# A change to a kernel

A Trainium2 kernel in raw Bass. Each change is traced through the code before it is run; then its result is given, and at the end why.

## The inputs

From the reference program:

~~~python
D_MODEL = 1024
BATCH = 1
SEQ = 512
DEPTH = 1
DEC_BATCH = 1
DEC_SEQ = 64
PAST_LEN = 512
CHUNK = 64
EPS = 1e-6
MIX_W = D_MODEL
SSD_W = MIX_W // 2
S5_W = MIX_W - SSD_W
SSD_HEAD_DIM = 64
SSD_HEADS = SSD_W // SSD_HEAD_DIM
SSD_GROUPS = 2
SSD_STATE = 128
CONV_K = 4
CONV_CH = SSD_W + 2 * SSD_GROUPS * SSD_STATE
S5_GROUP_CH = 16
S5_GROUPS = S5_W // S5_GROUP_CH
S5_STATE = 64
N_PROJ = SSD_W + CONV_CH + SSD_HEADS + S5_W
MEM_LEN = 256
X_HEADS = 4
X_HEAD_DIM = D_MODEL // X_HEADS
N_EXPERT_GROUPS = 4
EXPERTS_PER_GROUP = 8
N_EXPERTS = N_EXPERT_GROUPS * EXPERTS_PER_GROUP
TOP_K_INNER = 2
EXPERT_FF = 256
kernel_name = "hymba_ssd_s5_memxattn_hmoe_stream_step"
~~~

The reference program's inputs, by name, type and shape:

~~~text
x_prompt: float32 [1, 512, 1024]
x_sample: float32 [1, 64, 1024]
cache_conv: float32 [1, 1, 3, 1024]
state_ssd: float32 [1, 1, 8, 64, 128]
state_s5_re: float32 [1, 1, 32, 64]
state_s5_im: float32 [1, 1, 32, 64]
cache_mem_k: float32 [1, 1, 256, 4, 256]
cache_mem_v: float32 [1, 1, 256, 4, 256]
mem_prompt: float32 [1, 256, 1024]
norm_mix: float32 [1, 1024]
w_in: float32 [1, 1024, 2056]
conv_w: float32 [1, 4, 1024]
conv_b: float32 [1, 1024]
dt_bias: float32 [1, 8]
a_log: float32 [1, 8]
d_skip: float32 [1, 8]
ssd_norm: float32 [1, 512]
s5_a_re: float32 [1, 32, 64]
s5_a_im: float32 [1, 32, 64]
s5_log_dt: float32 [1, 32]
s5_b_re: float32 [1, 32, 64, 16]
s5_b_im: float32 [1, 32, 64, 16]
s5_c_re: float32 [1, 32, 16, 64]
s5_c_im: float32 [1, 32, 16, 64]
s5_d: float32 [1, 32, 16]
s5_w_glu: float32 [1, 512, 512]
w_out: float32 [1, 1024, 1024]
norm_x: float32 [1, 1024]
norm_mem: float32 [1, 1024]
w_q: float32 [1, 1024, 1024]
w_k: float32 [1, 1024, 1024]
w_v: float32 [1, 1024, 1024]
w_o: float32 [1, 1024, 1024]
norm_ffn: float32 [1, 1024]
w_router_group: float32 [1, 1024, 4]
b_router_group: float32 [1, 4]
w_router_expert: float32 [1, 1024, 4, 8]
b_router_expert: float32 [1, 4, 8]
w_gate: float32 [1, 32, 1024, 256]
w_up: float32 [1, 32, 1024, 256]
w_down: float32 [1, 32, 256, 1024]
norm_final: float32 [1024]
~~~

## The kernel

This version passes the check below. Parts that the changes do not touch are left out, as marked.

~~~python
from contextlib import ExitStack
import concourse.bass as bass
from concourse import mybir
ALU = mybir.AluOpType
ACT = mybir.ActivationFunctionType
AX = mybir.AxisListType
F32 = mybir.dt.float32
I32 = mybir.dt.int32
U32 = mybir.dt.uint32
P = 128
D = 1024
KD = D // P
NP, NS = 512, 64
T = NP + NS
TOK = [(0, 128), (128, 128), (256, 128), (384, 128), (512, 64)]
NT = len(TOK)
# ... lines 17 to 19 left out
HEADS, HD, NST = 8, 64, 128
CONV_K, CONV_CH = 4, 1024
N_PROJ = 2056
COL_Z, COL_XBC, COL_DT, COL_U = 0, 512, 1536, 1544
GRP, GC, SN = 32, 16, 64
# ... lines 25 to 29 left out
NG, EG, NE, FF = 4, 8, 32, 256
CW = 256
SLOTS = 6
CONV_COLS = 3 + NP + 3 + NS
# ... lines 34 to 36 left out
CAP = 80
DEAL = 5 if CAP % 5 == 0 else 4
DB = 32
XS = 96
PASSES = -(-T // CAP)
SETS = 5
BODY = 4
SKIP = float(1 << 12)
# ... lines 45 to 53 left out
AS_GIVEN = ["x_prompt", "x_sample", "cache_mem_v", "norm_x", "norm_ffn", "norm_final", "w_gate", "w_up", "w_down"]
RETURNED = [("y_prompt", (1, NP, D)), ("y_sample", (1, NS, D)), ("conv", (P, 48)), ("ssd", (2, P, HEADS * HD)),
            ("s5", (P, 64)), ("mem_k", (P, KD * MEM)), ("mem_v", (MEM, D))]
def plan_psum():
    plan = []
    def add(stage, who, *index):
        plan.append((stage, index, who))
# ... lines 61 to 128 left out
    for h in range(2):
        add("hT", "act", NT - 1, h)
# ... lines 131 to 143 stand in the diff
        if n >= 1:
            add("pT", "act", n - 1)
# ... lines 146 to 149 left out
        for m, h in Q_FILL.get(n, ()):
            add("q", "act", m, h)
        if n >= O_STEP:
            o_tile(n - O_STEP)
    o_tile(NT - 1)
    add("route", "dve", NT - 2)
    for h in range(2):
        add("fT", "act", NT - 1, h)
# ... lines 158 to 163 stand in the diff
def build(nc, a, o):
    plan = plan_psum()
    job, rank, count = {}, {}, {"act": 0, "dve": 0}
    for j, (stage, index, who) in enumerate(plan):
        count[who] += 1
        job[(stage,) + index] = j
        rank[j] = (who, count[who])
# ... lines 171 to 174 left out
    with ExitStack() as ctx:
        def sb(name, shape, dt=F32):
            return ctx.enter_context(nc.sbuf_tensor(name, shape, dt))
        def sem(name):
            return ctx.enter_context(nc.semaphore(name))
# ... lines 180 to 182 left out
        gain = sb("gain_rows", [P, 2, D])
        conv = sb("conv_io", [P, 8 * CONV_COLS])
        reg_r = sb("region_r", [P, 4096])
        reg_t = sb("region_t", [P, 4096])
        reg_g = sb("region_g", [P, 4608])
        reg_u = sb("region_u", [P, 5120])
        rows = sb("row_stage", [P, 3, D])
        ident = sb("ident", [P, P])
        tri_le = sb("tri_le", [P, P])
# ... lines 192 to 200 stand in the diff
        b_rt = small_rows[:, 0:NG + NE]
        dt_b = small_rows[:, NG + NE:NG + NE + HEADS]
        a_lg = small_rows[:, NG + NE + HEADS:]
# ... lines 204 to 219 left out
        stat = sb("norm_stats", [P, 15, 18])
# ... lines 221 to 224 left out
        xT = act_a[:, :].rearrange("p (k t) -> p k t", k=KD)
# ... lines 226 to 257 left out
        SS = view(reg_r, 0, 2 * PAIRS, NJ + 1)
# ... lines 259 to 284 left out
        H = view(reg_u, 0, NT, D)
        xg = [view(reg_r, 1024 * i, D) for i in range(2)]
        yo = [view(reg_r, 2048 + 1024 * i, D) for i in range(2)]
        xgT = [view(reg_t, XS * KD * i, KD, XS) for i in range(2)]
        gact = [view(reg_t, 2 * XS * KD + 160 * i, 2, CAP) for i in range(2)]
        hid = [rows[:, 1, 160 * i:160 * i + 2 * CAP].rearrange("p (j l) -> p j l", j=2) for i in range(2)]
        class Home:
            def __init__(self, reg, first, end):
                self.reg, self.at, self.end = reg, first, end
            def take(self, *shape):
                n = 1
                for k in shape:
                    n *= k
                v = view(self.reg, self.at, *shape)
# ... lines 299 to 317 stand in the diff
        r_m1, r_m2 = best[:, :, 0:1], best[:, :, 1:2]
        best_at = sb("best_at", [P, 8], U32)
        best_pr = sb("best_priority", [P, 2])
        prio = lasting.take(NE)
        slot_id = lasting2.take(CAP)
        tok = [lasting2.take(NT, 2) for _ in range(2)]
# ... lines 324 to 334 left out
        filled = sem("psum_filled")
        emptied = {"act": sem("emptied_by_act"), "dve": sem("emptied_by_dve")}
# ... lines 337 to 341 left out
        s5_loaded, cols_loaded, small_loaded = sem("s5_loaded"), sem("columns_loaded"), sem("small_loaded")
        c_ready, x_summed, x_normed = sem("c_negated"), sem("x_squares_summed"), sem("x_normed")
        gained_dve, gained_act = sem("x_gained_by_dve"), sem("x_gained_by_act")
        f_squared, conv_kept = sem("last_rows_squared"), sem("last_conv_inputs_kept")
# ... lines 346 to 352 stand in the diff
        x_squared = sem("x_squared")
        small_done = sem("act_small_done")
# ... lines 355 to 372 left out
        f_stored = [sem(f"ffn_rows_stored{i}") for i in range(3)]
# ... lines 374 to 378 left out
        iota_ready, route_ask, route_done, ind_ready, flag_ready = [sem(n) for n in
            ("iota_ready", "route_exp_asked", "route_exp_done", "indicators_ready", "overflow_flag_ready")]
        table_step, oh_ready, slots_filled, idx_ready, pass_done = [sem(n) for n in
            ("table_step", "slot_onehots_ready", "slots_filled", "indices_ready", "pass_scattered")]
        gx_copied, gy_copied = sem("gather_index_copied"), sem("scatter_index_copied")
        gathered, scattered = [sem("gathered0"), sem("gathered1")], [sem("scattered0"), sem("scattered1")]
        turned_x, first_turned = sem("xg_turned"), sem("first_xg_other_half_turned")
        xT_act, xT_dve = sem("xgT_by_act"), sem("xgT_by_dve")
# ... lines 387 to 403 left out
        def wait_filled(eng, *key):
            eng.wait_ge(filled, job[key] + 1)
            return bank_of(*key)
        def wait_emptied(eng, *key):
            who, n = rank[job[key]]
            eng.wait_ge(emptied[who], n)
# ... lines 410 to 422 left out
        NORM_H, NORM_F, NORM_Y = 0, 5, 10
        LAST = NE // 2 - 1
# ... lines 425 to 462 left out
        def _(sp):
# ... lines 464 to 476 left out
            first = chunks[0].rearrange("p (k n) -> p k n", k=KD)
# ... lines 478 to 536 left out
            def sp_pass(p):
# ... lines 538 to 549 left out
                whole = (NE - 1 - SETS) // BODY
# ... lines 551 to 555 left out
            def rows_scattered(p):
                first = p * (LAST + 1)
# ... lines 558 to 586 left out
        def _(pool):
            n = [0]
            def step(ins):
                n[0] += 1
                return ins.then_inc(pstep, 1)
            def sync():
                pool.wait_ge(pstep, n[0])
# ... lines 594 to 663 left out
            for i in range(3):
                pool.wait_ge(f_stored[i], 16 * len(range(i, NT, 3)))
            def gather(n, i, p, reused=True):
                b, N = n % 2, NE * p + 2 * i + n
                if reused:
                    pool.wait_ge(turned_x, N - 1)
                    pool.wait_ge(xT_dve, N - 1)
                    pool.sem_inc(waits_done, 1)
                    pool.tensor_copy(cur_x[0:CAP, b:b + 1], idx_x[0:CAP, bass.ds(2 * i + n, 1)]).then_inc(gx_copied, 1)
                    pool.wait_ge(gx_copied, (NE - 2) * p + 2 * i + (n - 1))
                    pool.sem_inc(waits_done, 1)
                    rows_now = cur_x[0:CAP, b:b + 1]
                else:
                    rows_now = idx_x[0:CAP, n:n + 1]
                pool.indirect_dma_start(
                    out=xg[b][0:CAP], out_offset=None, in_=xf_dram[:, :],
                    in_offset=bass.IndirectOffsetOnAxis(ap=rows_now, axis=0),
                    bounds_check=T - 1, oob_is_err=False).then_inc(gathered[b], 16)
            def scatter(n, i, p, reused=True):
                b, N = n % 2, NE * p + 2 * i + n
                if reused:
                    pool.wait_ge(scattered[b], 16 * (NE // 2) * p + 16 * i + 16 * (n // 2))
                    pool.sem_inc(waits_done, 1)
# ... lines 687 to 690 left out
                pool.sem_inc(waits_done, 1)
# ... lines 692 to 694 left out
                    bounds_check=2 * T - 1, oob_is_err=False).then_inc(scattered[b], 16)
            def pool_pass(p):
# ... lines 697 to 704 stand in the diff
                with pool.Fori(0, (NE - 6) // 2) as i:
                    for n in range(3, 5):
                        gather(n + 3, i, p)
# ... lines 708 to 712 left out
                pool.sem_inc(pass_done, 1)
# ... lines 714 to 716 left out
        def _(pe):
            def claim(*key):
                j = job[key]
                if j >= 8:
                    who, m = rank[j - 8]
                    pe.wait_ge(emptied[who], m)
                return banks[j % 8]
            def turn(out, in_):
                m = in_.shape[0]
                return pe.transpose(out, in_, ident[0:m, 0:m])
            def turn_rows(stage, t, first, L):
                for h in range(2):
                    ps = claim(stage, t, h)
                    if h == 0:
                        pe.wait_ge(normed, first + t + 1)
                    for k in range(4):
                        kk = 4 * h + k
                        m = turn(ps[:, P * k:P * k + L], rows[0:L, t % 3, P * kk:P * (kk + 1)])
                    m.then_inc(filled, 1)
            pe.wait_ge(ident_ready, 1)
            def project_half(stage, c, mt, h, x, await_k=None):
# ... lines 738 to 750 left out
            def x_squares_total(h):
                ps = claim("xss", h)
                pe.wait_ge(x_summed, h + 1)
                pe.matmul(ps[:, 0:HALF], ones[:, :], squares[h][:, 0, :], start=True, stop=True).then_inc(filled, 1)
# ... lines 755 to 837 left out
            def y_blocks(i):
# ... lines 839 to 847 left out
                for qq in range(4):
                    q = 4 * i + qq
                    for ri in range(2):
                        for g2 in range(2):
                            half = slice(SN * g2, SN * (g2 + 1))
# ... lines 853 to 1071 left out
            def route_tile(t):
                t0, L = TOK[t]
                ps = claim("route", t)
                wait_emptied(pe, "fT", t, 1)
                for k in range(KD):
                    for half in range(L // HD):
                        m = pe.matmul(ps[HD * half:HD * (half + 1), 0:NG + NE],
                                      xT[:, k, t0 + HD * half:t0 + HD * (half + 1)], w_rt[:, k, :],
                                      start=(k == 0), stop=(k == KD - 1))
                m.then_inc(filled, 1)
            def rank_tile(t):
                L = TOK[t][1]
                ps = claim("rank", t)
                pe.wait_ge(ind_ready, t + 1)
# ... lines 1086 to 1108 stand in the diff
                scores(n)
                if n >= 1:
                    values(n - 1)
                for m, h in Q_FILL.get(n, ()):
                    wait_chunk(pe, CH_Q + m // 2)
                    project_half("q", CH_Q + m // 2, m, h, xT)
# ... lines 1115 to 1145 stand in the diff
            def turn_first(pp, p):
                turn_x(pp, 0)
                for k in range(4):
                    m = turn(banks[1][:, CAP * k:CAP * (k + 1)], xg[0][0:CAP, k::KD])
                m.then_inc(first_turned, 1)
            def gate_up(N, n, i, p, reused=True):
                s, b = set_of(n), n % 2
                gate, up = [w.rearrange("p (k n) -> p k n", k=KD) for w in WSET[s][0:2]]
                pe.wait_ge(xT_act, N + 1)
                pe.wait_ge(xT_dve, N + 1)
                if reused:
                    pe.wait_ge(hid_ready, N)
                for part, (w, done) in enumerate(((gate, gate_done), (up, gu_done))):
                    wait_expert_chunk(pe, part, n, i, p)
                    for j in range(2):
                        for k in range(KD):
                            for half in range(2):
                                cols = slice(HD * half, HD * (half + 1))
# ... lines 1164 to 1182 left out
            def pe_pass(p):
                again = not isinstance(p, int)
                N0 = NE * p
                if again:
                    pe.wait_ge(oh_ready, p + NT)
# ... lines 1188 to 1197 stand in the diff
                with pe.Fori(0, turns) as i:
                    for n in range(2, 2 + BODY):
                        turn_x(p * (NE // 2) + i * (BODY // 2) + n // 2, n % 2)
                        if n == 2:
                            down_rows(N0 + i * BODY + 1, BODY + 1, i - 1, p)
# ... lines 1203 to 1223 left out
        def _(act):
            act.dma_start(s5p[:, :, :].rearrange("p k q -> p (k q)"), a["s5_cols"]).then_inc(par_loaded, 16)
            act.dma_start(cols[:, :], a["cols"]).then_inc(cols_loaded, 16)
            act.dma_start(s5d[:, :], a["s5_d"]).then_inc(par_loaded, 16)
            def copy_out(dst, src, *key, scale=1.0, func=ACT.Copy):
                act.activation(dst, src, func, scale=scale).then_inc(emptied["act"], 1)
            def rstd(n):
                L = norm_len(n)
                act.wait_ge(ms_ready, n + 1)
                act.activation(stat[0:L, n, 16:17], stat[0:L, n, 15:16], ACT.Sqrt).then_inc(rstd_ready, 1)
            def turned(stage, t, dst, t0, L):
                for h in range(2):
                    ps = wait_filled(act, stage, t, h)
                    copy_out(dst[:, 4 * h:4 * h + 4, t0:t0 + L], ps[:, :].rearrange("p (k l) -> p k l", k=4)[:, :, 0:L])
# ... lines 1238 to 1372 left out
            def copy_keys(c):
                for half in range(2):
                    ps = wait_filled(act, "k_mem", c, half)
# ... lines 1376 to 1410 left out
            def probs(n):
# ... lines 1412 to 1420 left out
                m.then_inc(emptied["act"], 1)
            def o_tile(t):
                t0, L = TOK[t]
                if t < NT - 1:
                    rstd(NORM_F + t)
# ... lines 1426 to 1432 stand in the diff
                    act.wait_ge(f_squared, 1)
                    act.activation(stat[0:L, k, 15:16], stat[0:L, k, 14:15], ACT.Sqrt, scale=1.0 / D,
                                   bias=eps_col[0:L, :]).then_inc(rstd_ready, 1)
                act.wait_ge(normed, NORM_F + t + 1)
                act.dma_start(xf_dram[t0:t0 + L, :], rows[0:L, t % 3, :]).then_inc(f_stored[t % 3], 16)
            for n in range(2 * NT + 1):
# ... lines 1439 to 1450 left out
                    copy_q(m, h)
                if n > O_STEP:
# ... lines 1453 to 1460 stand in the diff
            def copy_x(pp, b):
                act.wait_ge(turned_x, 2 * pp + (b + 1))
                act.activation(xgT[b][:, 4:8, 0:CAP], banks[b][:, 0:4 * CAP].rearrange("p (k l) -> p k l", k=4), ACT.Copy)\
                    .then_inc(xT_act, 1)
            def act_expert(pp, b, last=False, reused=True):
                act.wait_ge(gate_done, 2 * pp + (b + 1))
# ... lines 1467 to 1470 left out
                act.wait_ge(dn_done, 4 * pp + (2 * b + 1))
                if reused:
                    act.wait_ge(scattered[b], 16 * pp)
                for blk in range(2):
                    act.activation(yo[b][DB * blk:DB * (blk + 1), 3 * CW:D], down_block(b, blk, 3), ACT.Copy)
                act.activation(yo[b][0:CAP, 0:512], banks[4 + 2 * b][0:CAP, :], ACT.Copy).then_inc(yo_act, 1)
# ... lines 1477 to 1483 stand in the diff
                    for b in range(2):
                        act_expert(first + i, b)
                for b in range(2):
                    act_expert(first + LAST, b, last=(b == 1))
            act.sem_inc(yo_act, 1)
            act_pass(0)
            overflow_passes(act, act_pass)
            for n, t in enumerate(LATE):
# ... lines 1492 to 1496 left out
                act.activation(stat[0:L, k, 15:16], stat[0:L, k, 14:15], ACT.Sqrt, scale=1.0 / D,
                               bias=eps_col[0:L, :]).then_inc(rstd_ready, 1)
        @block.vector
        def _(dve):
            n = [0]
            def step(ins):
                n[0] += 1
                return ins.then_inc(dstep, 1)
            def sync():
                dve.wait_ge(dstep, n[0])
            def link(ins):
                step(ins)
                sync()
            def tt(out, x, y, op=ALU.mult):
                return dve.tensor_tensor(out, x, y, op)
            def copy_out(dst, src):
                dve.tensor_copy(dst, src).then_inc(emptied["dve"], 1)
            def stats(k, x, L):
                for h in range(2):
                    step(dve.bn_stats(stat[0:L, k, 6 * h:6 * h + 6], x[:, 512 * h:512 * (h + 1)]))
                sync()
                link(dve.bn_aggr(stat[0:L, k, 12:14], stat[0:L, k, 0:12]))
                link(dve.scalar_tensor_tensor(stat[0:L, k, 14:15], stat[0:L, k, 12:13], stat[0:L, k, 12:13],
                                              stat[0:L, k, 13:14], ALU.mult, ALU.add))
                link(dve.tensor_scalar(stat[0:L, k, 17:18], stat[0:L, k, 14:15], EPS, None, ALU.add))
                dve.reciprocal(stat[0:L, k, 15:16], stat[0:L, k, 17:18]).then_inc(ms_ready, 1)
            def scale_rows(k, out, x, g, L):
                dve.wait_ge(rstd_ready, k + 1)
                dve.scalar_tensor_tensor(out, x, stat[0:L, k, 16:17], gain[0:L, g, :], ALU.mult, ALU.mult)\
                    .then_inc(normed, 1)
            def gain_x(h):
                dve.wait_ge(xT_loaded[2 * h], 16)
                for k in range(4):
                    dve.tensor_scalar(gained[h][:, k, :], xT[:, k, HALF * h:HALF * (h + 1)], vecT[:, k, 9:10], None,
                                      ALU.mult).then_inc(gained_dve, 1)
            def add_up(v, last):
                link(tt(v[:, 0:4], v[:, 0:4], v[:, 4:8], ALU.add))
                link(tt(v[:, 0:2], v[:, 0:2], v[:, 2:4], ALU.add))
                tt(v[:, 0], v[:, 0], v[:, 1], ALU.add).then_inc(last, 1)
# ... lines 1536 to 1642 left out
            for ri in range(2):
                for g2 in range(2):
                    half = slice(SN * g2, SN * (g2 + 1))
# ... lines 1646 to 1691 left out
            first = SS[:, :, 65:66].rearrange("p a o -> p (a o)")
# ... lines 1693 to 1812 left out
            for c, (t0, L) in enumerate(TOK):
# ... lines 1814 to 1817 left out
                if c > 0:
                    ps = wait_filled(dve, "yoff", c)
                    wait_emptied(dve, "cs", c)
                    tt(ac, ps[:, 0:4 * L].rearrange("p (i l) -> p i l", i=4), EC[b][:, :, 0:L])\
                        .then_inc(emptied["dve"], 1)
                    ps = wait_filled(dve, "ydiag", c)
                    wait_emptied(dve, "yoff", c)
                    tt(ac, ps[:, 0:4 * L].rearrange("p (i l) -> p i l", i=4), ac, ALU.add).then_inc(emptied["dve"], 1)
# ... lines 1826 to 1828 left out
                else:
                    ps = wait_filled(dve, "ydiag", c)
                    dve.wait_ge(xsd_ready, c + 1)
                    tt(ac, ps[:, 0:4 * L].rearrange("p (i l) -> p i l", i=4), xsd[b][:, :, 0:L], ALU.add)\
                        .then_inc(emptied["dve"], 1)
# ... lines 1834 to 1844 left out
                tt(st, st, ps[:, :], ALU.add).then_inc(emptied["dve"], 1)
# ... lines 1846 to 1848 left out
            dve.tensor_copy(sstat[0:NS, 0, 4:5], ps[0:NS, 4:5]).then_inc(emptied["dve"], 1)
# ... lines 1850 to 1852 left out
            dve.reciprocal(sstat[:, 2, :], sstat[:, 1, :]).then_inc(small_ask, 1)
            for half in range(2):
                ps = wait_filled(dve, "rbc", half)
# ... lines 1856 to 1859 left out
                ins.then_inc(emptied["dve"], 1)
            wait_emptied(dve, "rbc", 1)
            dve.tensor_copy(sstat[:, 1, :], sstat[:, 2, :]).then_inc(mix_done, 1)
            def residual(stage, first, turned, g, t):
                L = TOK[t][1]
                for h in range(2):
                    ps = wait_filled(dve, stage, t, h)
                    x = H[0:L, t, 512 * h:512 * (h + 1)]
# ... lines 1868 to 1883 stand in the diff
            for t in range(NT):
                residual("out", NORM_H, "hT", 0, t)
            def routing_constants():
# ... lines 1887 to 1889 left out
                step(dve.tensor_copy(slot_id, iot[:, 0:CAP]))
                for k in range(2):
# ... lines 1892 to 1908 stand in the diff
                w, top = r_w[0:L, 0:NG], r_top[0:L, 0:1]
                link(dve.scalar_tensor_tensor(w, lg_g[0:L, t, :], gm, prio[0:L, 0:NG], ALU.is_equal, ALU.mult))
                link(dve.tensor_reduce(top, w, AX.X, ALU.max))
                far = r_far[0:L, 0:NG]
                link(dve.tensor_scalar(far, w, top, FAR, ALU.not_equal, ALU.mult))
                wait_emptied(dve, "route", t)
                sel, prs = r_sel[0:L, :], best_pr[0:L, :]
                link(tt(sel.rearrange("p (g e) -> p g e", g=NG), lg_e[0:L, t, :].rearrange("p (g e) -> p g e", g=NG),
                        far.unsqueeze(2).to_broadcast([L, NG, EG]), ALU.add))
# ... lines 1918 to 1957 stand in the diff
            dve.wait_ge(gain_loaded[1], 16)
            for n_ in range(2 * NT + 1):
                if n_ < 2 * NT:
                    heads, b = 1 if TOK[n_ % NT][1] == NS else 2, n_ % 2
                    ps = wait_filled(dve, "score", n_)
                    dve.tensor_reduce(amax[:, n_, 0:heads], ps[:, 0:MEM * heads].rearrange("p (h m) -> p h m", h=heads),
                                      AX.X, ALU.max, negate=True).then_inc(mx_ready, 1)
                    wait_emptied(dve, "score", n_)
                    link(dve.reciprocal(arec[:, n_, 0:heads], asum[:, n_, 0:heads]))
                    tt(PR[b][:, 0:heads], PR[b][:, 0:heads],
                       arec[:, n_, 0:heads].unsqueeze(2).to_broadcast([P, heads, MEM])).then_inc(pn_ready, 1)
# ... lines 1969 to 1972 left out
                             ps[:, :].rearrange("p (i l) -> p i l", i=4)[:, :, 0:L])
                if n_ >= O_STEP:
# ... lines 1975 to 1987 stand in the diff
                    for blk in range(3):
                        m = dve.transpose(
                            xgT[b][DB * part:DB * (part + 1), 0:4, DB * blk:DB * (blk + 1)],
                            xg[b][DB * blk:DB * (blk + 1), CW * part:CW * (part + 1)]
                            .rearrange("p (c k) -> p k c", k=KD)[:, 0:4])
# ... lines 1993 to 1999 stand in the diff
                b = n % 2
                dve.wait_ge(silu_done, NE * p + 2 * i + (n + 1))
# ... lines 2002 to 2004 left out
            def dve_rows(n, i, p, reused=True):
                b = n % 2
                dve.wait_ge(dn_done, 2 * NE * p + 4 * i + (2 * n + 2))
                if reused:
# ... lines 2009 to 2017 stand in the diff
                dve.tensor_scalar(flag[:, :], r_out, float(CAP), None, ALU.is_gt).then_inc(flag_ready, 1)
                dve.wait_ge(route_done, 1)
                link(dve.tensor_reduce(r_gs, r_gl, AX.X, ALU.add))
                link(dve.reciprocal(r_gp, r_gs))
                link(dve.tensor_scalar(r_e, r_d, 1.0, None, ALU.add))
                link(dve.reciprocal(r_gs, r_e))
                g1, g2_ = [gates[:, k, :].unsqueeze(2) for k in range(2)]
                link(tt(g1, r_gs, r_gp))
                link(tt(g2_, g1, r_d))
                dve.wait_ge(f_stored[0], 32)
                for k in range(2):
                    m = tt(diag[:, k], ident[:, :].unsqueeze(1).to_broadcast([P, 4, P]),
                           gates[:, k, 0:4].unsqueeze(2).to_broadcast([P, 4, P]))
                    m.then_inc(diag_ready, 1)
            def dve_pass(p):
                first = p * (LAST + 1)
                again = not isinstance(p, int)
                if again:
# ... lines 2036 to 2045 stand in the diff
                    table = wait_filled(dve, "slots")
                x = dve.tensor_scalar(idx_x[0:CAP, :], table[0:CAP, 0:NE], SKIP, None, ALU.add)
                if not again:
                    x.then_inc(idx_ready, 1)
                y = dve.tensor_scalar(idx_y[0:CAP, :], table[0:CAP, NE:2 * NE], SKIP, None, ALU.add)
                if again:
# ... lines 2052 to 2062 stand in the diff
                    for n in range(2, 4):
                        turn_half(n + 1, i, p, 0)
# ... lines 2065 to 2074 left out
            dve.sem_inc(yo_dve, 1)
            dve_pass(0)
            overflow_passes(dve, dve_pass)
            def combine(n):
# ... lines 2079 to 2088 left out
                dve.scalar_tensor_tensor(H[0:L, t, :], y2[t][0:L, 0, :], gates[0:L, 0, t:t + 1], H[0:L, t, :],
                                         ALU.mult, ALU.add).then_inc(y2_added, 1)
                dve.wait_ge(y2_added, [u for u in LATE if u not in BY_PE].index(t) + 1)
                dve.scalar_tensor_tensor(H[0:L, t, :], y2[t][0:L, 1, :], gates[0:L, 1, t:t + 1], H[0:L, t, :],
                                         ALU.mult, ALU.add).then_inc(h_final, 1)
            def final_rows(n):
                t = LATE[n]
                L, k = TOK[t][1], NORM_Y + t
                dve.wait_ge(rstd_ready, NORM_Y + n + 1)
                link(dve.reciprocal(stat[0:L, k, 16:17], stat[0:L, k, 15:16]))
                dve.scalar_tensor_tensor(y2[t][0:L, 1, :], H[0:L, t, :], stat[0:L, k, 16:17], gain[0:L, 0, :],
                                         ALU.mult, ALU.mult).then_inc(y_normed, 1)
# ... lines 2101 to 2106 left out
def laid_out(inputs):
    import numpy as np
    def whole(x):
        return np.ascontiguousarray(x)
# ... lines 2111 to 2115 left out
    def per_channel(row):
        return row.reshape(8, P).transpose(1, 0)
    def per_state(x):
        return x.reshape(PAIRS, 2, SN).transpose(1, 2, 0).reshape(P, PAIRS)
    given = {name: whole(inputs[name]) for name in AS_GIVEN}
    x = np.concatenate([inputs["x_prompt"][0], inputs["x_sample"][0]], 0)
    given["xT"] = whole(x.reshape(2, HALF, 2, 4, P).transpose(0, 2, 4, 3, 1).reshape(2, 2, P, 4 * HALF))
    for name, m in (("memT", inputs["mem_prompt"]), ("ksT", inputs["cache_mem_k"])):
        given[name] = whole(m.reshape(MEM, KD, P).transpose(2, 1, 0).reshape(P, KD * MEM))
# ... lines 2125 to 2131 stand in the diff
                                inputs["state_s5_im"])], 1))
    given["s5_d"] = whole(inputs["s5_d"].reshape(PAIRS, 2 * GC).T)
    given["s5_c"] = whole(np.concatenate([c.reshape(PAIRS, 2, GC, SN).transpose(1, 3, 0, 2).reshape(P, PAIRS * GC)
                                          for c in (inputs["s5_c_re"], inputs["s5_c_im"])], 1))
# ... lines 2136 to 2152 left out
def as_returned(r):
    import numpy as np
    conv = r["conv"].reshape(P, 2, 8, 3).transpose(1, 3, 2, 0).reshape(2, 1, 1, 3, CONV_CH)
# ... lines 2156 to 2160 left out
    return tuple(np.ascontiguousarray(v) for v in out)
def kernel(**inputs):
# ... lines 2163 to 2166 left out
    given = laid_out({name: np.asarray(v) for name, v in inputs.items()})
# ... lines 2168 to 2176 left out
~~~

## The check

Each version is built for the chip and then run in the instruction-level simulator with its race detector on. The run must end, and the outputs must be finite and agree with the reference within bounds. A version can fail by a data race, a semaphore race, a deadlock, NaN or inf, wrong values, a read of memory that it has not written, or a refusal by the build. The simulator fills memory that was never written with NaN and refuses most reads of bytes that still belong to an earlier tile. The race detector takes semaphore waits and drains, with what follows from them, as order. Queue order serves between TensorE's matmuls and transposes, except in the row-tile case below; on another engine it does not order a compute instruction's write after an earlier compute instruction's read, whatever the distance. It also counts as data races, when nothing orders them, two engines on one PSUM bank and 32-partition quadrant, reads included; two matmuls from different row tiles of one tiling mode into one bank and quadrant; and two Pool instructions in which different Q7 cores both read or both write the same 16 partitions, the cores being counted from each operand's start partition. A wait on an engine's compute instruction covers its earlier compute instructions. Most reads of SBUF or PSUM bytes last written under another tensor's name are refused, padding included.

## Change 1, to the kernel above

~~~diff
--- before.py
+++ after.py
@@ -131,13 +131,17 @@
     for m, h in Q_FIRST:
         add("q", "act", m, h)
     def o_tile(t):
+        last = t == NT - 1
+        if last:
+            for h in range(2):
+                add("fT", "act", t - 1, h)
         if t >= 2:
             add("route", "dve", t - 2)
         if t >= 3:
             add("rank", "dve", t - 3)
         for h in range(2):
             add("o", "dve", t, h)
-        if t >= 1:
+        if t >= 1 and not last:
             for h in range(2):
                 add("fT", "act", t - 1, h)
     for n in range(2 * NT + 1):
@@ -158,6 +162,8 @@
     add("route", "dve", NT - 1)
     for t in range(NT - 3, NT):
         add("rank", "dve", t)
+    for h in range(2):
+        add("first", "dve", h)
     add("slots", "dve")
     add("total", "dve")
     return plan
@@ -192,9 +198,10 @@
         tri_gt = sb("tri_gt", [P, P])
         tri_lt = sb("tri_lt", [P, P])
         ones = sb("ones", [P, P])
-        cols = sb("channel_columns", [P, 8 * 11 + 4])
+        cols = sb("channel_columns", [P, 8 * 13 + 4])
         vecT = cols[:, 0:88].rearrange("p (k v) -> p k v", k=8)
         dsk = cols[:, 88:92]
+        gain_f, gain_x0 = cols[:, 92:100], cols[:, 100:108]
         w_dt = sb("w_dt", [P, KD, HEADS])
         w_rt = sb("w_router", [P, KD, NG + NE])
         small_rows = sb("small_rows", [P, NG + NE + 2 * HEADS])
@@ -299,19 +306,21 @@
                 self.at += n
                 assert self.at <= self.end
                 return v
-        passing, lasting, lasting2 = Home(reg_t, 0, 1920), Home(conv, 4096, 8 * CONV_COLS), Home(reg_g, 4096, 4608)
+        passing, lasting, lasting2 = Home(reg_r, 2048, 4096), Home(conv, 4096, 8 * CONV_COLS), Home(reg_g, 4096, 4608)
         lg_e = passing.take(NT, NE)
-        ind = [passing.take(NT, NE) for _ in range(2)]
+        ind = passing.take(NT, 2, NE)
         before = passing.take(NT, NE)
-        oh = [passing.take(NT, CAP) for _ in range(2)]
+        oh = passing.take(NT, 2, CAP)
+        first_oh = passing.take(NT, CAP)
         r_w = passing.take(NE)
         r_far = passing.take(NE)
         r_sel = passing.take(NE)
-        r_sel2 = passing.take(NE)
+        r_at = passing.take(2, NE)
+        r_miss = passing.take(2)
         r_top = passing.take(4)
-        r_out = passing.take(1)
         mv = [lasting.take(NT, 2, NE), lasting2.take(NT, 2, NE)]
-        r_k = [lasting.take(NT, 1) for _ in range(2)]
+        r_k = lasting.take(NT, 2)
+        r_out = lasting.take(1)
         lg_g, r_gl = [lasting.take(NT, NG) for _ in range(2)]
         r_gm, r_d, r_gs, r_gp, r_e = [lasting.take(NT, 1) for _ in range(5)]
         best = lasting.take(NT, 8)
@@ -346,7 +355,8 @@
         memT_loaded, m_squared, m_summed, m_normed = [sem(n) for n in
             ("memT_loaded", "memory_squared", "memory_squares_summed", "memory_normed")]
         gain_loaded = [sem("gain_loaded0"), sem("gain_loaded1")]
-        route_loaded = sem("router_weights_loaded")
+        route_loaded, route_gained = sem("router_weights_loaded"), sem("router_weights_gained")
+        first_chosen = sem("first_expert_slots_chosen")
         ident_ready, consts = sem("identity_ready"), sem("consts_ready")
         dstep, astep, pstep = sem("dve_step"), sem("act_step"), sem("pool_step")
         ms_ready, rstd_ready, normed = sem("ms_ready"), sem("rstd_ready"), sem("rows_normed")
@@ -697,8 +707,13 @@
                 again = not isinstance(p, int)
                 pool.wait_ge(idx_ready, p + 1)
                 pool.sem_inc(waits_done, 1)
-                for n in range(3):
-                    gather(n, 0, p, reused=n >= 2)
+                if again:
+                    for n in range(3):
+                        gather(n, 0, p, reused=n >= 2)
+                else:
+                    for n in range(1, 3):
+                        gather(n, 0, p, reused=False)
+                    pool.sem_inc(gx_copied, 1)
                 for n in range(3):
                     gather(n + 3, 0, p)
                     scatter(n, 0, p, reused=again or n >= 2)
@@ -1086,23 +1101,33 @@
                 if t >= 1:
                     pe.matmul(ps[0:L, 0:NE], ones[:, 0:L], before[:, t, :], start=True, stop=False)
                 for k in range(2):
-                    m = pe.matmul(ps[0:L, 0:NE], tri_lt[0:L, 0:L], ind[k][0:L, t, :],
+                    m = pe.matmul(ps[0:L, 0:NE], tri_lt[0:L, 0:L], ind[0:L, t, k, :],
                                   start=(t == 0 and k == 0), stop=(k == 1))
                 m.then_inc(filled, 1)
             def route_earlier(t):
+                if t == NT - 1:
+                    turn_stream(t - 1)
                 if t == 2:
-                    pe.wait_ge(route_loaded, 16)
+                    pe.wait_ge(route_gained, 1)
                 if t >= 2:
                     route_tile(t - 2)
                 if t >= 3:
                     rank_tile(t - 3)
+            def turn_stream(t):
+                L = TOK[t][1]
+                for h in range(2):
+                    ps = claim("fT", t, h)
+                    wait_emptied(pe, "o", t, h)
+                    for k in range(4):
+                        m = turn(ps[:, P * k:P * k + L], H[0:L, t, P * (4 * h + k):P * (4 * h + k + 1)])
+                    m.then_inc(filled, 1)
             def o_tile(t):
                 wait_emptied(pe, "pv", NT + t)
                 if t < NT - 1:
                     route_earlier(t)
                 token_tile("o", CH_O, mix, t, between=lambda: route_earlier(t))
-                if t >= 1:
-                    turn_rows("fT", t - 1, NORM_F, TOK[t - 1][1])
+                if 1 <= t < NT - 1:
+                    turn_stream(t - 1)
             for n in range(2 * NT + 1):
                 if n >= 1:
                     turn_probs(n - 1)
@@ -1115,31 +1140,48 @@
                 if n >= O_STEP:
                     o_tile(n - O_STEP)
             o_tile(NT - 1)
-            route_tile(NT - 2)
-            turn_rows("fT", NT - 1, NORM_F, TOK[NT - 1][1])
-            route_tile(NT - 1)
-            for t in range(NT - 3, NT):
-                rank_tile(t)
             def slot_table(ps, t):
                 L = TOK[t][1]
                 for k in range(2):
-                    m = pe.matmul(ps[0:CAP, 0:2 * NE], oh[k][0:L, t, :], mv[k][0:L, t].rearrange("p v e -> p (v e)"),
+                    m = pe.matmul(ps[0:CAP, 0:2 * NE], oh[0:L, t, k, :], mv[k][0:L, t].rearrange("p v e -> p (v e)"),
                                   start=(t == 0 and k == 0), stop=(t == NT - 1 and k == 1))
                 return m
+            def first_rows(t):
+                L = TOK[t][1]
+                pe.wait_ge(first_chosen, t + 1)
+                for k in range(KD):
+                    m = pe.matmul(first_ps[k // 4][:, CAP * (k % 4):CAP * (k % 4 + 1)], H[0:L, t, k::KD],
+                                  first_oh[0:L, t, :], start=(t == 0 and k % 4 == 0),
+                                  stop=(t == NT - 1 and k % 4 == 3))
+                    if t == NT - 1 and k % 4 == 3:
+                        m.then_inc(filled, 1)
+            route_tile(NT - 2)
+            turn_stream(NT - 1)
+            first_ps = [claim("first", h) for h in range(2)]
+            first_rows(0)
+            route_tile(NT - 1)
+            rank_tile(NT - 3)
+            first_rows(1)
+            rank_tile(NT - 2)
+            first_rows(2)
             ps = claim("slots")
-            for t in range(NT):
+            for t in range(2):
+                pe.wait_ge(oh_ready, t + 1)
+                slot_table(ps, t)
+            first_rows(3)
+            rank_tile(NT - 1)
+            first_rows(4)
+            for t in range(2, NT):
                 pe.wait_ge(oh_ready, t + 1)
                 m = slot_table(ps, t)
             m.then_inc(filled, 1)
-            ps = claim("total")
-            pe.matmul(ps[:, 0:NE], ones[:, :], before[:, NT - 1, :], start=True, stop=False)
-            for k in range(2):
-                m = pe.matmul(ps[:, 0:NE], ones[0:NS, :], ind[k][0:NS, NT - 1, :], start=False, stop=(k == 1))
-            m.then_inc(filled, 1)
-            for who in ("act", "dve"):
-                pe.wait_ge(emptied[who], count[who])
+            def last_use_emptied(*numbers):
+                for j in range(len(plan) - 8, len(plan)):
+                    if j % 8 in numbers:
+                        who, m = rank[j]
+                        pe.wait_ge(emptied[who], m)
             def turn_x(pp, b):
-                pe.wait_ge(gathered[b], 16 * pp + 16)
+                pe.wait_ge(gathered[b], 16 * pp + 16 * b)
                 for k in range(4):
                     m = turn(banks[b][:, CAP * k:CAP * (k + 1)], xg[b][0:CAP, 4 + k::KD])
                 m.then_inc(turned_x, 1)
@@ -1188,10 +1230,23 @@
                     for t in range(NT):
                         m = slot_table(banks[0], t)
                     m.then_inc(slots_filled, 1)
-                pe.wait_ge(idx_ready, p + 1)
-                turn_first(N0 // 2 if not again else p * (NE // 2), p)
+                if again:
+                    pe.wait_ge(idx_ready, p + 1)
+                    turn_first(p * (NE // 2), p - 1)
+                else:
+                    pe.sem_inc(turned_x, 1)
+                    last_use_emptied(2, 3)
                 gate_up(N0, 0, 0, p, reused=again)
+                if not again:
+                    ps = claim("total")
+                    pe.matmul(ps[:, 0:NE], ones[:, :], before[:, NT - 1, :], start=True, stop=False)
+                    for k in range(2):
+                        m = pe.matmul(ps[:, 0:NE], ones[0:NS, :], ind[0:NS, NT - 1, k, :], start=False, stop=(k == 1))
+                    m.then_inc(filled, 1)
+                    last_use_emptied(0, 1)
                 turn_x(p * (NE // 2), 1)
+                if not again:
+                    last_use_emptied(4, 5, 6, 7)
                 down_rows(N0, 0, 0, p, reused=again)
                 gate_up(N0 + 1, 1, 0, p)
                 turns = (NE - 4) // BODY
@@ -1426,7 +1481,6 @@
                 else:
                     k = NORM_F + t
                     act.wait_ge(f_stored[t % 3], 16)
-                    wait_filled(act, "fT", t - 3, 1)
                     wait_emptied(act, "o", t, 1)
                     act.activation(rows[0:L, t % 3, :], H[0:L, t, :], ACT.Square, accum_out=stat[0:L, k, 14:15])\
                         .then_inc(f_squared, 1)
@@ -1453,8 +1507,8 @@
                     turned("fT", n - O_STEP - 1, xT, *TOK[n - O_STEP - 1])
             o_tile(NT - 2)
             turned("fT", NT - 2, xT, *TOK[NT - 2])
+            turned("fT", NT - 1, xT, *TOK[NT - 1])
             o_tile(NT - 1)
-            turned("fT", NT - 1, xT, *TOK[NT - 1])
             act.wait_ge(route_ask, 1)
             act.activation(r_gl, r_gl, ACT.Exp)
             act.activation(r_d, r_d, ACT.Exp).then_inc(route_done, 1)
@@ -1477,7 +1531,8 @@
             def act_pass(p):
                 first = p * (LAST + 1)
                 again = not isinstance(p, int)
-                copy_x(first, 0)
+                if again:
+                    copy_x(first, 0)
                 for b in range(2):
                     act_expert(first, b, reused=again)
                 with act.Fori(1, LAST) as i:
@@ -1868,16 +1923,14 @@
                     p0 = NS * h if L == NS else 0
                     tt(x, x, ps[p0:p0 + L, :], ALU.add).then_inc(emptied["dve"], 1)
                 if first == NORM_F and t == NT - 1:
-                    k = first + t
-                    dve.wait_ge(rstd_ready, k + 1)
-                    link(dve.reciprocal(stat[0:L, k, 16:17], stat[0:L, k, 15:16]))
-                else:
-                    wait_emptied(dve, stage, t, 1)
-                    stats(first + t, H[0:L, t, :], L)
+                    return
+                wait_emptied(dve, stage, t, 1)
+                stats(first + t, H[0:L, t, :], L)
                 if t >= 3:
-                    wait_filled(dve, turned, t - 3, 1)
                     if first == NORM_F:
                         dve.wait_ge(f_stored[t % 3], 16)
+                    else:
+                        wait_filled(dve, turned, t - 3, 1)
                 scale_rows(first + t, rows[0:L, t % 3, :], H[0:L, t, :], g, L)
             dve.wait_ge(h_loaded, 16 * NT)
             dve.wait_ge(gain_loaded[0], 16)
@@ -1892,17 +1945,22 @@
                     step(dve.tensor_scalar(tok[k][:, :, 0], iot[:, CAP:CAP + NT], -SKIP, None, ALU.add))
                     step(dve.tensor_scalar(tok[k][:, :, 1], iot[:, CAP + NT:CAP + 2 * NT], k - SKIP, None, ALU.add))
                 step(dve.tensor_copy(prio, iot[:, CAP + 2 * NT:]))
-                for k in range(2):
-                    step(dve.memset(r_k[k], 0.0))
+                step(dve.memset(r_k, 0.0))
                 step(dve.memset(lg_g, 0.0))
                 for v in (r_gm, best):
                     step(dve.memset(v, 0.0))
                 sync()
+                dve.wait_ge(cols_loaded, 16)
+                dve.wait_ge(route_loaded, 16)
+                tt(w_rt[:, :, :], w_rt[:, :, :], gain_f.unsqueeze(2).to_broadcast([P, KD, NG + NE]))\
+                    .then_inc(route_gained, 1)
             def choose(t):
                 L = TOK[t][1]
                 ps = wait_filled(dve, "route", t)
-                step(tt(lg_g[0:L, t, :], ps[0:L, 0:NG], b_rt[0:L, 0:NG], ALU.add))
-                tt(lg_e[0:L, t, :], ps[0:L, NG:NG + NE], b_rt[0:L, NG:], ALU.add).then_inc(emptied["dve"], 1)
+                rstd = stat[0:L, NORM_F + t, 16:17]
+                step(dve.scalar_tensor_tensor(lg_g[0:L, t, :], ps[0:L, 0:NG], rstd, b_rt[0:L, 0:NG], ALU.mult, ALU.add))
+                dve.scalar_tensor_tensor(lg_e[0:L, t, :], ps[0:L, NG:NG + NE], rstd, b_rt[0:L, NG:], ALU.mult, ALU.add)\
+                    .then_inc(emptied["dve"], 1)
                 sync()
                 gm = r_gm[0:L, t, :]
                 link(dve.tensor_reduce(gm, lg_g[0:L, t, :], AX.X, ALU.max))
@@ -1918,40 +1976,42 @@
                 link(dve.max(best[0:L, t, :], sel))
                 link(dve.max_index(best_at[0:L, :], best[0:L, t, :], sel))
                 link(dve.tensor_scalar(prs, best_at[0:L, 0:2], -1.0, float(NE), ALU.mult, ALU.add))
-                for k in range(2):
-                    m = dve.tensor_scalar(ind[k][0:L, t, :], prio[0:L, :], prs[:, k:k + 1], None, ALU.is_equal)
-                m.then_inc(ind_ready, 1)
+                tt(ind[0:L, t], prio[0:L, :].unsqueeze(1).to_broadcast([L, 2, NE]),
+                   prs.unsqueeze(2).to_broadcast([L, 2, NE]), ALU.is_equal).then_inc(ind_ready, 1)
                 dve.wait_ge(ind_ready, t + 1)
-                for k in range(2):
-                    step(tt(mv[k][0:L, t], ind[k][0:L, t, :].unsqueeze(1).to_broadcast([L, 2, NE]),
-                            tok[k][0:L, t, :].unsqueeze(2).to_broadcast([L, 2, NE])))
                 if t < NT - 1:
                     nxt = before[:, t + 1, :]
                     if t == 0:
-                        link(tt(nxt, ind[0][:, t, :], ind[1][:, t, :], ALU.add))
+                        link(tt(nxt, ind[:, t, 0, :], ind[:, t, 1, :], ALU.add))
                     else:
-                        link(tt(nxt, before[:, t, :], ind[0][:, t, :], ALU.add))
-                        link(tt(nxt, nxt, ind[1][:, t, :], ALU.add))
+                        link(tt(nxt, before[:, t, :], ind[:, t, 0, :], ALU.add))
+                        link(tt(nxt, nxt, ind[:, t, 1, :], ALU.add))
+                for k in range(2):
+                    step(tt(mv[k][0:L, t], ind[0:L, t, k, :].unsqueeze(1).to_broadcast([L, 2, NE]),
+                            tok[k][0:L, t, :].unsqueeze(2).to_broadcast([L, 2, NE])))
+                sync()
+            def choose_first(t):
+                L = TOK[t][1]
+                miss, at = r_miss[0:L, 0:1], r_miss[0:L, 1:2]
+                link(dve.tensor_scalar(miss, ind[0:L, t, 0, 0:1], ind[0:L, t, 1, 0:1], -1.0, ALU.add, ALU.add))
+                ps = wait_filled(dve, "rank", t)
+                link(dve.scalar_tensor_tensor(at, miss, SKIP, ps[0:L, 0:1], ALU.mult, ALU.add))
+                dve.tensor_scalar(first_oh[0:L, t, :], slot_id[0:L, :], at, stat[0:L, NORM_F + t, 16:17],
+                                  ALU.is_equal, ALU.mult).then_inc(first_chosen, 1)
+                dve.wait_ge(first_chosen, t + 1)
             def place(t):
                 L = TOK[t][1]
                 ps = wait_filled(dve, "rank", t)
-                for k in range(2):
-                    step(tt(r_sel[0:L, :], ind[k][0:L, t, :], ps[0:L, 0:NE]))
-                    sync()
-                    m = dve.tensor_reduce(r_k[k][0:L, t, :], r_sel[0:L, :], AX.X, ALU.add)
-                    if k == 0:
-                        link(m)
-                m.then_inc(emptied["dve"], 1)
+                link(tt(r_at[0:L], ind[0:L, t], ps[0:L, 0:NE].unsqueeze(1).to_broadcast([L, 2, NE])))
+                dve.tensor_reduce(r_k[0:L, t, :], r_at[0:L], AX.X, ALU.add).then_inc(emptied["dve"], 1)
                 wait_emptied(dve, "rank", t)
-                for k in range(2):
-                    m = dve.tensor_scalar(oh[k][0:L, t, :], slot_id[0:L, :], r_k[k][0:L, t, :], None, ALU.is_equal)
-                    if k == 0:
-                        link(m)
-                m.then_inc(oh_ready, 1)
+                tt(oh[0:L, t], slot_id[0:L, :].unsqueeze(1).to_broadcast([L, 2, CAP]),
+                   r_k[0:L, t, :].unsqueeze(2).to_broadcast([L, 2, CAP]), ALU.is_equal).then_inc(oh_ready, 1)
             def o_tile(t):
                 if t >= 2:
                     choose(t - 2)
                 if t >= 3:
+                    choose_first(t - 3)
                     place(t - 3)
                 residual("o", NORM_F, "fT", 1, t)
             routing_constants()
@@ -1975,13 +2035,28 @@
                     o_tile(n_ - O_STEP)
             o_tile(NT - 1)
             choose(NT - 2)
+            L, k = TOK[NT - 1][1], NORM_F + NT - 1
+            dve.wait_ge(rstd_ready, k + 1)
+            link(dve.reciprocal(stat[0:L, k, 16:17], stat[0:L, k, 15:16]))
             choose(NT - 1)
-            for t in range(NT - 3, NT):
-                place(t)
+            choose_first(NT - 3)
+            choose_first(NT - 2)
+            dve.wait_ge(f_stored[(NT - 1) % 3], 16)
+            dve.scalar_tensor_tensor(rows[0:L, (NT - 1) % 3, :], H[0:L, NT - 1, :], stat[0:L, k, 16:17],
+                                     gain[0:L, 1, :], ALU.mult, ALU.mult).then_inc(normed, 1)
+            choose_first(NT - 1)
+            place(NT - 3)
+            place(NT - 2)
+            place(NT - 1)
+            for half in range(2):
+                ps = wait_filled(dve, "first", half)
+                tt(xgT[0][:, 4 * half:4 * half + 4, 0:CAP], ps[:, 0:4 * CAP].rearrange("p (k l) -> p k l", k=4),
+                   gain_x0[:, 4 * half:4 * half + 4].unsqueeze(2).to_broadcast([P, 4, CAP])).then_inc(emptied["dve"], 1)
+                dve.sem_inc(xT_dve if half == 0 else xT_act, 1)
             def turn_half(n, i, p, half, reused=True):
                 b = n % 2
                 if half == 0:
-                    dve.wait_ge(gathered[b], 16 * (NE // 2) * p + 16 * i + 16 * (n // 2 + 1))
+                    dve.wait_ge(gathered[b], 16 * (NE // 2) * p + 16 * i + 16 * (n // 2 + b))
                     if reused:
                         dve.wait_ge(gu_done, NE * p + 2 * i + (n - 1))
                 for part in (2 * half, 2 * half + 1):
@@ -1993,7 +2068,7 @@
                 if half == 1:
                     m.then_inc(xT_dve, 1)
             def copy_first(p):
-                dve.wait_ge(first_turned, p + 1)
+                dve.wait_ge(first_turned, p)
                 dve.tensor_copy(xgT[0][:, 0:4, 0:CAP], banks[1][:, 0:4 * CAP].rearrange("p (k l) -> p k l", k=4))\
                     .then_inc(xT_dve, 1)
             def dve_hidden(n, i, p):
@@ -2009,9 +2084,10 @@
                     dve.wait_ge(scattered[b], 16 * (NE // 2) * p + 16 * i + 16 * (n // 2))
                 dve.tensor_copy(yo[b][DB * 2:CAP, 3 * CW:D], down_block(b, 2, 3))
                 dve.tensor_copy(yo[b][0:CAP, 2 * CW:3 * CW], banks[5 + 2 * b][0:CAP, 0:CW]).then_inc(yo_dve, 1)
-            def expert_gates():
+            def ask_exps():
                 step(tt(r_d, r_m2, r_m1, ALU.subtract))
                 tt(r_gl, lg_g, r_gm.to_broadcast([P, NT, NG]), ALU.subtract).then_inc(route_ask, 1)
+            def expert_gates():
                 ps = wait_filled(dve, "total")
                 dve.tensor_reduce(r_out, ps[:, 0:NE], AX.X, ALU.max).then_inc(emptied["dve"], 1)
                 wait_emptied(dve, "total")
@@ -2036,10 +2112,9 @@
                     dve.wait_ge(pass_done, p)
                     dve.tensor_scalar(slot_id, slot_id, float(CAP), None, ALU.add).then_inc(table_step, 1)
                     dve.wait_ge(table_step, p)
-                    for k in range(2):
-                        m = tt(oh[k], slot_id.unsqueeze(1).to_broadcast([P, NT, CAP]),
-                               r_k[k].to_broadcast([P, NT, CAP]), ALU.is_equal)
-                    m.then_inc(oh_ready, 1)
+                    tt(oh.rearrange("p t k c -> p (t k) c"), slot_id.unsqueeze(1).to_broadcast([P, 2 * NT, CAP]),
+                       r_k.rearrange("p t k -> p (t k)").unsqueeze(2).to_broadcast([P, 2 * NT, CAP]), ALU.is_equal)\
+                        .then_inc(oh_ready, 1)
                     dve.wait_ge(slots_filled, p)
                     table = banks[0]
                 else:
@@ -2052,11 +2127,14 @@
                     y.then_inc(idx_ready, 1)
                 else:
                     y.then_inc(emptied["dve"], 1)
-                    expert_gates()
-                copy_first(p)
+                    ask_exps()
+                if again:
+                    copy_first(p)
                 for n in range(2):
                     turn_half(n + 1, 0, p, 0, reused=again or n > 0)
                     dve_hidden(n, 0, p)
+                    if n == 0 and not again:
+                        expert_gates()
                     turn_half(n + 1, 0, p, 1)
                     dve_rows(n, 0, p, reused=again)
                 with dve.Fori(0, (NE - 4) // 2) as i:
@@ -2125,7 +2203,9 @@
     rows = list(inputs["conv_w"][0]) + [inputs["conv_b"][0], np.tile(inputs["ssd_norm"][0], 2)] \
         + list(inputs["cache_conv"][0, 0]) + [inputs["norm_mix"][0], inputs["norm_mem"][0]]
     skip = np.repeat(inputs["d_skip"].reshape(4, 2).T, HD, axis=0)
-    given["cols"] = whole(np.concatenate([np.stack([per_channel(r) for r in rows], 2).reshape(P, 88), skip], 1))
+    norm_f = inputs["norm_ffn"][0]
+    given["cols"] = whole(np.concatenate([np.stack([per_channel(r) for r in rows], 2).reshape(P, 88), skip,
+                                          per_channel(norm_f), norm_f.reshape(P, KD)], 1))
     log_dt = np.broadcast_to(inputs["s5_log_dt"].reshape(GRP, 1), (GRP, SN))
     given["s5_cols"] = whole(np.concatenate(
         [per_state(v) for v in (inputs["s5_a_re"], inputs["s5_a_im"], log_dt, inputs["state_s5_re"],
~~~

### Trace

1. Hunks in order.
- plan: fT(3) moves ahead of route 2 in the last tile, and two "first" jobs come before slots.
- `cols` grows to 108 columns, adding `gain_f` and `gain_x0`.
- `passing` moves from `reg_t` 0..1920 to `reg_r` 2048..4096; `ind`, `oh`, `r_k` merge; `first_oh`, `r_at`, `r_miss` are new; `r_out` goes to `lasting`.
- New semaphores `route_gained`, `first_chosen`.
- Pool: no gather of expert 0 in pass 0, one `sem_inc(gx_copied)`.
- PE: `turn_stream` transposes H itself; `first_rows`; the tail is reordered; `last_use_emptied` replaces the full wait; "total" moves behind gate_up 0.
- ACT: one fT wait dropped, fT(4) turned before `o_tile(4)`, no `copy_x(first, 0)` in pass 0.
- DVE: the router weight takes the gain, logits take rstd; `choose_first`; xgT[0] is written from PSUM; `expert_gates` moves later.
- Host: `cols` gains two blocks.

2. Space and columns. `passing` sums to 160+320+160+800+400+32·3+64+2+4 = 2006 of 2048 floats. `lasting` gains one float; the printed takes are 468 of 560. The host builds 88+4+8+8 = 108 columns. Fits.

3. Are the values right? The router: xT now holds raw H, `w_rt` is multiplied by `per_channel(norm_f)`, where [p,k] is channel 128k+p, as `P * (4 * h + k)` transposes it. `choose` multiplies by stat column 16, the same factor `scale_rows` uses. The first expert: `H[0:L, t, k::KD]` gives channel 8p+k on partition p, and `norm_f.reshape(P, KD)` is 8p+k. `miss` is 0 for a token of expert 0 and -1 otherwise, so `at` is the rank or below -3000, and no slot 0..79 matches the latter. Values agree.

4. Does `filled` count in plan order? PE order at the end is route 3, fT4 (2), route 4, rank 2, 3, 4, first (2, at t=4, k=3 and k=7), slots, total. The plan has just that. In the last o tile `route_earlier(4)` does fT3, route 2, rank 1 before the o fills, provided `token_tile` (left out) calls `between` there, as the plan already needed for route and rank. DVE empties route 3, route 4, rank 2, 3, 4, first, slots, total; ACT empties fT3 then fT4. Consistent.

5. Does the tail deadlock? With N the plan length, first is N-4 and N-3, whose predecessors are o(4,1) and route 3. PE `first_rows(0)` needs `choose_first(0)`, done in DVE's tile 3. DVE after residual 4: choose 3, wait `rstd_ready` 10. ACT reaches that after fT4, which PE turns right after route 3. Then choose 4 needs route 4, which PE does after `first_rows(0)`. `choose_first(2)` needs rank 2, filled before `first_rows(1)`; `choose_first(3)` needs rank 3, filled before `first_rows(2)`. The claim of slots needs fT(4,0), emptied by ACT. Rank 4 follows `first_rows(3)`, and its `first_chosen` 5 releases `first_rows(4)`. slot_table 0 and 1 need `oh_ready` 2, placed in the o tiles. No cycle.

6. PSUM bits. Each "first" bank holds four 80-column groups. Only k%4==0 at t=0 has `start`; the other three find their bits cleared and overwrite, which is the first idiom the Trainium skill gives under PSUM. Later tiles accumulate. The K=64 tile starts at partition 0. Right.

7. Bank waits. "total" is now filled after gate_up 0, and `last_use_emptied(2, 3)` precedes it. If total lay in bank 2 or 3, PE would wait for its own later fill. Its number is N-1 mod 8, and plan lines 61 to 128 are left out, so this cannot be computed. For the other residues the later waits (0,1) and (4..7) come after total's fill, and DVE empties it after `dve_hidden(0)`, which needs only gate_up 0. This place stays open.

8. `dve.sem_inc(xT_dve ...)` and `sem_inc(xT_act ...)` follow the two xgT[0] writes. Can they fire before the write ends? The Trainium skill (PSUM page) says a sequencer-only increment is no completion signal. PE also waits `last_use_emptied(2, 3)`: with first in banks 2 and 3, or slots there, the tt's own `emptied` increment closes it. The check also counts a wait on an engine's compute instruction as covering its earlier compute instructions. Plausibly covered, though it rests on the bank numbers.
Could ACT's later increment meet `xT_act` ≥ 1? ACT's first step is `wait_ge(gate_done, 1)`, behind that very PE wait. Closed.

9. Gather counts. Pass 0 gives gathered[0] only from n=2, so n=2 waits 16·(0+1+0)=16, and n=1 waits 16·(0+1). In pass p, n=0 waits 256p, and 15+16(p-1)+1 = 16p gathers agree. `turned_x`: `sem_inc` 1, `turn_x(0,1)` 2, and gather 3 waits 2. `xT_dve`: 1 from the first half, 2 from expert 1. `gx_copied`: `sem_inc` 1, copy of n=3 makes 2, and it waits 2. `first_turned` waits p. All match.

10. `hid[0]` lies in `rows[:, 1]`, which ACT's DMA of tile 4 reads. Formerly expert 0's gather ordered this. Now `turn_half(1, 0, p, 0)` precedes `dve_hidden(0)` and waits gathered[1] ≥ 16, and pool waits `16 * len(range(i, NT, 3))` on every `f_stored` before gathering. Closed by that line.

11. `rows` reuse: no PE read of `rows` remains for fT, so the dropped fT waits guard nothing; `f_stored[t % 3]` stays. Tile 4: ACT's Square into row 1 is behind `f_stored[1]`, and DVE's write is behind `rstd_ready` 10.

12. `passing` over yo: `before` and `ind` are read by total, ahead of `down_rows` on PE, and yo writers wait `dn_done`. `oh` and `first_oh` are read still earlier. An overflow pass rewrites `oh` after `pass_done`; whether that includes the scatters is in lines left out. Who else uses `reg_r` 2048..4096 during attention is left out too. xgT[0] takes floats that `passing` used before, so those were free.

13. Neighbours on DVE: `r_at`, `r_miss`, `first_oh` are each linked or waited before reuse. `first_oh` for t=4 follows the linked reciprocal. `place` has one PSUM input. `route_loaded` is now waited before the attention loop; its DMA's place on the queue is left out.

14. Weighing. The counts, values and cross-engine waits that print all close. What remains is the bank of total, the home of `passing`, and the early `route_loaded` wait, all on unseen lines, with a deadlock ranked first among them. The riskiest new access is the write of `hid[0]` without expert 0's gather, closed by the gathered[1] wait in `turn_half`. The forecast is a pass.

Verdict before the run: it passes the check (chance of passing: 71 in 100).

### Result

The version passed the check.

## Why change 1 passed

A near version deadlocked:

~~~text
DeadlockException: Deadlock detected!
simulate(): machine quiescent with 49 timeline(s) still parked — deadlock:
  core 0 I-214: parked on SemWait { wait: SyncWait { sync_type: semaphore, id: 237, ant_name: Some("gate_up_done"), wait_mode: sem_ge_imm, wait_value: Some(1), wait_reg: None }, receive_overhead_ns: 0 }
  core 0 I-3170: parked on SemWait { wait: SyncWait { sync_type: semaphore, id: 219, ant_name: Some("indicators_ready"), wait_mode: sem_ge_imm, wait_value: Some(4), wait_reg: None }, receive_overhead_ns: 29 }
[cut]
~~~

From that version to this one:

~~~diff
--- before.py
+++ after.py
@@ -157,10 +157,9 @@
             o_tile(n - O_STEP)
     o_tile(NT - 1)
-    add("rank", "dve", NT - 3)
     add("route", "dve", NT - 2)
     for h in range(2):
         add("fT", "act", NT - 1, h)
     add("route", "dve", NT - 1)
-    for t in range(NT - 2, NT):
+    for t in range(NT - 3, NT):
         add("rank", "dve", t)
     for h in range(2):
@@ -713,5 +712,4 @@
                         gather(n, 0, p, reused=n >= 2)
                 else:
-                    pool.sem_inc(gathered[0], 16)
                     for n in range(1, 3):
                         gather(n, 0, p, reused=False)
@@ -1158,5 +1156,4 @@
                     if t == NT - 1 and k % 4 == 3:
                         m.then_inc(filled, 1)
-            rank_tile(NT - 3)
             route_tile(NT - 2)
             turn_stream(NT - 1)
@@ -1164,4 +1161,5 @@
             first_rows(0)
             route_tile(NT - 1)
+            rank_tile(NT - 3)
             first_rows(1)
             rank_tile(NT - 2)
@@ -1184,5 +1182,5 @@
                         pe.wait_ge(emptied[who], m)
             def turn_x(pp, b):
-                pe.wait_ge(gathered[b], 16 * pp + 16)
+                pe.wait_ge(gathered[b], 16 * pp + 16 * b)
                 for k in range(4):
                     m = turn(banks[b][:, CAP * k:CAP * (k + 1)], xg[b][0:CAP, 4 + k::KD])
@@ -2041,6 +2039,6 @@
             dve.wait_ge(rstd_ready, k + 1)
             link(dve.reciprocal(stat[0:L, k, 16:17], stat[0:L, k, 15:16]))
+            choose(NT - 1)
             choose_first(NT - 3)
-            choose(NT - 1)
             choose_first(NT - 2)
             dve.wait_ge(f_stored[(NT - 1) % 3], 16)
@@ -2059,5 +2057,5 @@
                 b = n % 2
                 if half == 0:
-                    dve.wait_ge(gathered[b], 16 * (NE // 2) * p + 16 * i + 16 * (n // 2 + 1))
+                    dve.wait_ge(gathered[b], 16 * (NE // 2) * p + 16 * i + 16 * (n // 2 + b))
                     if reused:
                         dve.wait_ge(gu_done, NE * p + 2 * i + (n - 1))
~~~

The riskiest place is the numbering of `emptied["dve"]`. `wait_emptied` waits for `rank[job[key]]`, the job's place among its engine's jobs in the plan, so DVE must empty its jobs in plan order. Here DVE runs `choose(NT - 2)`, `choose(NT - 1)`, then `place(NT - 3)`, and only `place` empties a rank bank. The plan agrees: route 3, route 4, then `for t in range(NT - 3, NT)`.

The near version had `add("rank", "dve", NT - 3)` before route 3, with PE filling in that order. `choose_first` reads rank 2 without incrementing `emptied`, and `place(NT - 3)` still came last. If rank 2 has number r, route 3 has r+1. DVE's increment for route 3 brings the count only to r, and `wait_emptied(dve, "route", t)` in `choose(3)` waits for r+1, on the same queue as the later `place`. DVE stops before that call's `ind_ready` increment.

The message fits: `indicators_ready` is awaited at 4, which is `pe.wait_ge(ind_ready, t + 1)` in `rank_tile(3)`. The `gate_up_done` wait for 1 is downstream. DVE's own wait is not among the printed lines (cut), so that park is inferred. The rule comes from the code.

On a chip. No chip run of this version is shown, and a pass in the simulator leaves that open.

The trace in hindsight. The forecast was right. Step 4 decided it: it compared DVE's emptying order, route 3, route 4, rank 2, 3, 4, with the plan, the very match that the near version broke. It did not name `wait_emptied(dve, "route", t)`, the line that would hang. The sums (2006, 468), the plan offsets and the gather counts recompute. Steps 4, 7, 12 and 13 rested partly on left-out lines (`token_tile`, the bank of total, other users of `reg_r`, the router load), and step 8 on bank numbers. The run settles, for the simulator, that total's bank does not stall PE, that the `sem_inc` after the xgT[0] writes raises no race, and that the early `route_loaded` wait does not hang.

To carry over. When a change reorders jobs whose release waits are numbered from a plan list, check per engine that the releasing increments are issued in list order, and look for a wait on one's own release placed before an earlier-numbered one.
